# A change to a kernel

A Trainium2 kernel in raw Bass for eight cores. Each change is traced through the code before it is run; then its result is given, and at the end why.

## The inputs

From the reference program:

~~~python
D_MODEL = 1024
BATCH = 4
SEQ = 8192
DEPTH = 1
DEC_BATCH = 32
DEC_SEQ = 4
PAST_LEN = 16384
D_MIX = D_MODEL
D_LRU = D_MIX // 2
N_LRU_BLOCKS = 8
LRU_BLOCK = D_LRU // N_LRU_BLOCKS
CONV_WIDTH = 4
LRU_C = 8.0
D_ATTN = D_MIX - D_LRU
N_HEADS = 8
HEAD_DIM = D_ATTN // N_HEADS
DILATED_PATTERNS = ((128, 1), (512, 4), (2048, 16))
MAX_WINDOW = max(w for w, _ in DILATED_PATTERNS)
Q_BLOCK = 128
D_FF = -(-8 * D_MODEL // (3 * 256)) * 256
D_IN = 2 * D_LRU + 3 * D_ATTN
RMS_EPS = 1e-6
def setup_inputs(seed: int = 0) -> dict:
    key = jax.random.key(seed)
    ks = jax.random.split(key, 24)
    f32 = jnp.float32
    w_buf = min(MAX_WINDOW, PAST_LEN)
    nrm = lambda k, shape, s: jax.random.normal(k, shape, f32) * s
    u_a = jax.random.uniform(ks[10], (DEPTH, D_LRU), f32, minval=0.9, maxval=0.999)
    a_base = u_a ** (1.0 / LRU_C)
    lam = jnp.log(a_base) - jnp.log1p(-a_base)
    return {
        'x_prompt': nrm(ks[0], (BATCH, SEQ, D_MODEL), 1.0),
        'x_sample': nrm(ks[1], (DEC_BATCH, DEC_SEQ, D_MODEL), 1.0),
        'state_conv': nrm(ks[2], (DEPTH, DEC_BATCH, CONV_WIDTH - 1, D_LRU), 1.0),
        'state_lru': nrm(ks[3], (DEPTH, DEC_BATCH, D_LRU), 0.5),
        'cache_k': nrm(ks[4], (DEPTH, DEC_BATCH, w_buf, N_HEADS, HEAD_DIM), 1.0),
        'cache_v': nrm(ks[5], (DEPTH, DEC_BATCH, w_buf, N_HEADS, HEAD_DIM), 1.0),
        'norm_mix': 1.0 + nrm(ks[6], (DEPTH, D_MODEL), 0.01),
        'w_in': nrm(ks[7], (DEPTH, D_MODEL, D_IN), D_MODEL ** -0.5),
        'conv_w': nrm(ks[8], (DEPTH, CONV_WIDTH, D_LRU), CONV_WIDTH ** -0.5),
        'conv_b': nrm(ks[9], (DEPTH, D_LRU), 0.01),
        'lru_w_a': nrm(ks[11], (DEPTH, N_LRU_BLOCKS, LRU_BLOCK, LRU_BLOCK), LRU_BLOCK ** -0.5),
        'lru_b_a': nrm(ks[12], (DEPTH, D_LRU), 0.01),
        'lru_w_x': nrm(ks[13], (DEPTH, N_LRU_BLOCKS, LRU_BLOCK, LRU_BLOCK), LRU_BLOCK ** -0.5),
        'lru_b_x': nrm(ks[14], (DEPTH, D_LRU), 0.01),
        'lru_lambda': lam,
        'out_norm_lru': 1.0 + nrm(ks[15], (DEPTH, D_LRU), 0.01),
        'out_norm_attn': 1.0 + nrm(ks[16], (DEPTH, D_ATTN), 0.01),
        'w_out': nrm(ks[17], (DEPTH, D_MIX, D_MODEL), D_MIX ** -0.5),
        'norm_ffn': 1.0 + nrm(ks[18], (DEPTH, D_MODEL), 0.01),
        'w_gate': nrm(ks[19], (DEPTH, D_MODEL, D_FF), D_MODEL ** -0.5),
        'w_up': nrm(ks[20], (DEPTH, D_MODEL, D_FF), D_MODEL ** -0.5),
        'w_down': nrm(ks[21], (DEPTH, D_FF, D_MODEL), D_FF ** -0.5),
        'norm_final': 1.0 + nrm(ks[22], (D_MODEL,), 0.01),
    }
~~~

## The kernel

This version passes the check below. Parts that the changes do not touch are left out, as marked.

~~~python
from contextlib import ExitStack
import numpy as np
import ml_dtypes
import concourse.bass as bass
import concourse.mybir as mybir
from concourse.bass_utils import run_bass_kernel_spmd
F32 = mybir.dt.float32
BF16 = mybir.dt.bfloat16
AF = mybir.ActivationFunctionType
ALU = mybir.AluOpType
D = 1024
DL = 512
NH = 8
DH = 64
DFF = 2816
NFF = 22
DIN = 2560
TOK = 4096
SUB = 512
HALO = 4096
KVH = 2048
EPS = 1e-6
VW = NH * 65
VR = 4 * 192
SMP = 16
RING = 8
STEP = 88
UNITS = 7
NU = 4 * UNITS
TILES1 = [(0, 0), (1, 0), (1, 1), (2, 1), (2, 2), (3, 2), (3, 3), (4, 3)]
PIECES = [("kv", kc) for kc in range(8)] + [("gq", kc) for kc in range(8)] + [("wo", kc) for kc in range(8)]
# ... lines 32 to 34 left out
    def __init__(self, sem, step, known):
        self.sem = sem
        self.step = step
        self.known = known
        self.seen = {}
    def on(self, *event):
        assert event not in self.seen, event
        self.seen[event] = self.step * (len(self.seen) + 1)
        return self.sem, self.step
    def at(self, *event):
        return self.sem, (1 if self.known is None else self.known[event])
# ... lines 46 to 96 left out
def emit(nc, known):
    def din(name, shape, dt=F32):
        return nc.dram_tensor(name, list(shape), dt, kind="ExternalInput").ap()
    def dout(name, shape, dt=F32):
        return nc.dram_tensor(name, list(shape), dt, kind="ExternalOutput").ap()
    def dscr(name, shape, dt=BF16):
        return nc.dram_tensor(name, list(shape), dt, kind="Internal").ap()
# ... lines 104 to 150 left out
    def sig(name, step=1):
        sigs[name] = Sig(st.enter_context(nc.semaphore(name)), step, known and known[name])
        return sigs[name]
    def slots(name, n):
        return [sig("%s_%d" % (name, i), 16) for i in range(n)]
    with st:
        def sb(name, shape, dt=F32):
            return st.enter_context(nc.sbuf_tensor(name, list(shape), dt))
        psum = st.enter_context(nc.psum_tensor("psum", [128, 4096], F32))
        def bank(b, n=1):
            return psum[:, b * 512:(b + n) * 512]
        def bankb(b):
            return psum[:, b * 512:(b + 1) * 512].bitcast(BF16)
# ... lines 164 to 202 left out
        def view(mem, off, shape, dt=F32):
            n = int(np.prod(shape[1:]))
            size = 4 if dt == F32 else 2
            v = mem[:, off // 2:(off + n * size) // 2]
            if dt == F32:
                v = v.bitcast(F32)
            if len(shape) == 3:
                v = v.rearrange("p (a b) -> p a b", b=shape[2])
            elif len(shape) == 4:
                v = v.rearrange("p (a b c) -> p a b c", b=shape[2], c=shape[3])
            return v
# ... lines 214 to 218 left out
        E = [view(mem_g, 38912 + 2048 * i, [128, 1024], BF16) for i in range(3)]
# ... lines 220 to 242 left out
        ylru = view(mem_q, 12288, [128, 4, SUB], BF16)
        sg = [view(mem_q, 8192 + 2048 * i, [128, SUB]) for i in range(2)]
        u_odd = view(mem_q, 0, [128, 4, SUB + 3])
        mem_x = sb("mem_x", [128, 8192 // 2], BF16)
# ... lines 247 to 294 left out
        dve_gates, act_gates, pe_gates = sig("dve_gates"), sig("act_gates"), sig("pe_gates")
        pe_att, act_att, dve_att = sig("pe_att"), sig("act_att"), sig("dve_att")
        pool_sq = sig("pool_sq")
        pe_mix, act_mix, pool_mix, dve_mix = sig("pe_mix"), sig("act_mix"), sig("pool_mix"), sig("dve_mix")
        pe_ffn, act_ffn, pool_ffn, dve_ffn = sig("pe_ffn"), sig("act_ffn"), sig("pool_ffn"), sig("dve_ffn")
        pe_smp, act_smp, dve_smp = sig("pe_smp"), sig("act_smp"), sig("dve_smp")
        block = st.enter_context(nc.Block())
        def tokens(n):
            return (16, 1, 16) if n == SMP else (128, 4, SUB)
        def P(n):
            return 4 * (n % 2)
        def Q(n):
            return 4 - 4 * (n % 2)
        def u_of(n):
            return u_odd if n < 8 and n % 2 else u_main
        def tmp_of(n, c):
            return halo_t[c] if n < 8 else u_main[:, c, 3:3 + SUB]
        def xslot(n, blk):
            return blk % 2 if n <= 8 else 0
        def window(kind, j):
            return j % 2 + (2 if kind == "v" else 0)
        def gbank(n, i):
            return i % 4 if n < 8 else P(n) + i % 2
        def evac_by_act(n, kind):
            return kind in "ugs" or (kind == "v" and n != SMP)
        def tile_is(i):
            n, k = 8 + i // STEP, i % STEP
            return 0 <= i and k < 86 and not (n == SMP and k < 20)
        def tile_used(i):
            n, k = 8 + i // STEP, i % STEP
            if k < 12:
                return pe_proj.at(n + 1, "ugq"[k // 4], k % 4)
            if k < 16:
                return pe_proj.at(n + 1, "k", k - 12) if n + 1 < 12 else pe_proj.at(n + 1, "w", 0 if n + 1 == SMP else 3)
            if k < 20:
                return pe_proj.at(n + 1, "s", 3) if n + 1 == SMP else pe_proj.at(n + 1, "v", 3)
            if k < 64:
                return pe_ffn.at(n, "gu"[k % 2], (k - 20) // 2)
            return pe_ffn.at(n, "d", k - 64)
        def slot_of(n, k):
            return (STEP * (n - 8) + k) % RING
        def arrived(n, k):
            return ring_in[slot_of(n, k)].at(n, k)
        def sp_setup(sp):
            def one(out, in_):
                sp.dma_start(out=out, in_=in_).then_inc(*const_in.on(len(const_in.seen)))
            def few(out, in_):
                sp.dma_start(out=out, in_=in_, allow_slow_non_contiguous=True).then_inc(*const_in.on(len(const_in.seen)))
# ... lines 343 to 389 left out
        def sp_V(sp, n):
            for i in range(4):
                sp.wait_ge(*v_out[i].at(n))
            if n == 4:
                sp.wait_ge(*pool_w.at(NP1 - 1))
            if n >= 9:
                sp.wait_ge(*pe_att.at(n - 1, "pv", NU - 1))
            row = (n - 4) * SUB
            sp.dma_start(out=Vr[:, n % 5, :], in_=Vscr[row:row + SUB, :].rearrange("(p r) c -> p (r c)", r=4)).then_inc(*vr_in[n % 5].on(n))
# ... lines 399 to 413 left out
        def sp_res(sp, n, blk):
            bs, nb, NT = tokens(n)
            if blk >= 2:
                sp.wait_ge(*dve_mix.at(n, "x1", blk - 2, 1, 0))
            elif n == 8:
                sp.wait_ge(*pe_proj.at(8, "v", 3))
            else:
                sp.wait_ge(*pe_ffn.at(n - 1, "d", 21))
            src = x_smp[0:16, :] if n == SMP else xs[n * SUB + blk:(n + 1) * SUB:4, :]
            sp.dma_start(out=xres[blk % 2][0:bs], in_=src).then_inc(*xres_in[blk % 2].on(n, blk))
        def sp_y(sp, n, blk):
            bs, nb, NT = tokens(n)
            dst = o_ys[0:16, :] if n == SMP else o_y[(n - 8) * SUB + blk:(n - 7) * SUB:4, :]
            sp.wait_ge(*dve_ffn.at(n, "y", blk))
            sp.dma_start(out=dst, in_=y_st[blk % 2][0:bs]).then_inc(*y_out[blk % 2].on(n, blk))
        def sp_AC(sp, n):
# ... lines 430 to 463 left out
        def sp_DB(sp, n):
            if n == 7:
                return
            if n == 8:
                sp.wait_ge(*wd_out.at(NFF - 1))
            for k in range(64, 86):
                sp_tile(sp, n, k)
# ... lines 471 to 510 left out
        def tbank(n, blk):
            return 6 + blk % 2 if n <= 8 else Q(n) + 2
# ... lines 513 to 530 left out
        def pe_groups(pe, n, first, end):
            bs, nb, NT = tokens(n)
            every = groups(n)
            for i in range(first, min(end, len(every))):
                kind, j = every[i]
                pb = gbank(n, i)
                deep = 4 if n < 8 else 2
                if i == 0:
                    pe.wait_ge(*dve_norm.at(n, "xnT", nb - 1))
                if i >= deep:
                    was, wj = every[i - deep]
                    if evac_by_act(n, was):
                        pe.wait_ge(*act_proj.at(n, was, wj))
                    if not evac_by_act(n, was) or (was == "v" and n >= 12):
                        pe.wait_ge(*dve_proj.at(n, was, wj))
                elif 0 < n <= 8:
                    was, wj = groups(n - 1)[len(groups(n - 1)) - 4 + i]
                    pe.wait_ge(*act_proj.at(n - 1, was, wj))
                elif n > 8 and i == 0:
                    pe.wait_ge(*act_att.at(n - 1, "exp", NU - 1))
                if n <= 8:
                    w = wres
                    if i == 0 and n == 0:
                        pe.wait_ge(*dve_setup.at("u", 6))
                        pe.wait_ge(*act_setup.at("u", 7))
                    if n == 4 and i == 4:
                        pe.wait_ge(*pool_w.at(7))
                    if n == 8 and i == 4:
                        pe.wait_ge(*pool_w.at(15))
                else:
                    w = ring
                if kind in "vws":
                    k = 12 if kind == "w" else 16
                    if n > 8 and (kind == "w" or (kind == "v" and j == 0)):
                        for t in range(k, k + 4):
                            pe.wait_ge(*arrived(n - 1, t))
                    k0 = k if n <= 8 else slot_of(n - 1, k)
                    rows = slice(4 * j, 4 * j + 4) if kind == "s" else slice(j * bs, (j + 1) * bs)
                    m_rows = 4 if kind == "s" else bs
                    for kc in range(8):
                        m = pe.matmul(bank(pb)[0:m_rows, :].rearrange("p (c d) -> p c d", c=4), lhsT=xnT[:, kc, rows], rhs=w[:, k0:k0 + 4, kc, :],
                                      start=(kc == 0), stop=(kc == 7))
                else:
                    k = 4 * "ugqk".index(kind) + j
                    if n > 8:
                        pe.wait_ge(*arrived(n - 1, k))
                    k0 = k if n <= 8 else slot_of(n - 1, k)
                    for kc in range(8):
                        m = pe.matmul(bank(pb)[:, 0:NT], lhsT=w[:, k0, kc, :], rhs=xnT[:, kc, 0:NT], start=(kc == 0), stop=(kc == 7))
                m.then_inc(*pe_proj.on(n, kind, j))
        def gate_bank(n, x):
            return (4 if n < 8 else P(n)) + x
        def pe_gate(pe, n, c):
            src = s_ucb[:, c, :] if n == SMP else ucb[c % 2]
            NT = tokens(n)[2]
# ... lines 586 to 599 left out
        def pe_scores(pe, n, g):
            c, u = g // UNITS, g % UNITS
            b0 = P(n - 1)
            if g == 0:
                pe.wait_ge(*dve_proj.at(n, "k", 3))
                if n > 8:
                    pe.wait_ge(*dve_ffn.at(n - 1, "h", NFF - 1))
            else:
                pe.wait_ge(*act_att.at(n, "exp", g - 1))
            for i in range(4):
                for e in range(2):
                    qh = qT[e * 64:e * 64 + 64, c, :]
                    out = bank(b0 + e)[:, i * 128:(i + 1) * 128]
                    if u < 2:
                        kb, qb = TILES1[4 * u + i]
# ... lines 615 to 623 left out
        def pe_values(pe, n, g):
            c, u = g // UNITS, g % UNITS
            b0 = P(n - 1) + 2
            if g == 0:
                for kb in range(5):
# ... lines 629 to 634 left out
            for i in range(4):
                for e in range(2):
                    ob = bank(b0 + e)
                    hs = c * 192 + e * 64
                    ex = E[g % 3][:, e * 512 + i * 128:e * 512 + (i + 1) * 128]
                    if u < 2:
                        kb, qb = TILES1[4 * u + i]
                        m = pe.matmul(ob.rearrange("p (r t) -> p r t", r=4)[:, :, 32 * qb:32 * qb + 32], lhsT=V1[:, (4 * n + kb - 1) % 5, hs:hs + 128],
                                      rhs=ex.rearrange("p (r t) -> p r t", r=4), start=(u == 0 and i == 0), stop=False, skip_group_check=True)
                    else:
                        r, kb = (u - 2, i + 1) if u < 6 else (i, 0)
                        m = pe.matmul(ob[:, r * 128:(r + 1) * 128], lhsT=Vr[:, (n - 4 + kb) % 5, r * VR + hs:r * VR + hs + 128],
                                      rhs=ex, start=False, stop=(u == 6 and i == 3), skip_group_check=True)
            m.then_inc(*pe_att.on(n, "pv", g))
        def pe_ssq(pe, n):
            bs, nb, NT = tokens(n)
            sq = bank(Q(n) + 3)
            pe.wait_ge(*pool_sq.at(n, "l", 3))
            pe.wait_ge(*pool_sq.at(n, "a", 3))
            for blk in range(nb):
                ts = slice(blk * bs, (blk + 1) * bs)
                for z, src in ((0, ysl), (1, ysa)):
                    for c in range(4):
                        m = pe.matmul(sq[0:bs, 2 * blk + z:2 * blk + z + 1], lhsT=src[:, c, ts], rhs=ones_b[:, 0:1], start=(blk == 0 and z == 0 and c == 0),
                                      stop=(blk == nb - 1 and z == 1 and c == 3), skip_group_check=True)
            m.then_inc(*pe_mix.on(n, "ssq"))
        def pe_out(pe, n, blk):
            bs, nb, NT = tokens(n)
            ts = slice(blk * bs, (blk + 1) * bs)
            if blk == 0:
                pe.wait_ge(*dve_gates.at(n, "ylru", 3))
                if n == SMP:
                    pe.wait_ge(*dve_smp.at("head", 7))
                else:
                    pe.wait_ge(*dve_att.at(n, "y", 3, 1))
                if n == 8:
                    pe.wait_ge(*pool_w.at(NP1 - 1))
                    pe.wait_ge(*dve_gates.at(8, "w", 3))
                    pe.wait_ge(*dve_norm.at(9, "xnT", 3))
                else:
                    pe.wait_ge(*dve_ffn.at(n - 1, "add", 1, 3))
            for h in range(2):
                if blk > 0:
                    pe.wait_ge(*dve_mix.at(n, "x1", blk - 1, h, 1))
                for z, y in ((0, ylru), (1, yatt)):
                    for c in range(4):
                        m = pe.matmul(bank(P(n) + 2 * h + z)[0:bs, :], lhsT=y[:, c, ts], rhs=w_out_bf[:, 4 * z + c, h * 512:(h + 1) * 512], start=(c == 0), stop=(c == 3))
                    m.then_inc(*pe_mix.on(n, "out", blk, h, z))
        def pe_T2(pe, n, blk):
            bs, nb, NT = tokens(n)
            pv = bankb(Q(n) + 2)
            pe.wait_ge(*dve_mix.at(n, "xnb", blk))
            if blk > 0:
                pe.wait_ge(*dve_mix.at(n, "x2T", blk - 1))
            for kc in range(8):
                m = pe.transpose(pv[:, kc * 128:kc * 128 + bs], c_xnb[blk % 2][0:bs, kc * 128:(kc + 1) * 128], ident_b[0:bs, 0:bs])
            m.then_inc(*pe_mix.on(n, "xT", blk))
        def pe_AC(pe, n):
            if n == SMP:
                pe_ssq(pe, n)
                pe_out(pe, n, 0)
                pe_T2(pe, n, 0)
                return
            m = n + 1
            pe_groups(pe, m, 0, 2)
            pe_ssq(pe, n)
            pe_out(pe, n, 0)
            pe_groups(pe, m, 2, 4)
            pe_out(pe, n, 1)
            pe_T2(pe, n, 0)
            pe_groups(pe, m, 4, 6)
            pe_out(pe, n, 2)
            pe_T2(pe, n, 1)
            pe_groups(pe, m, 6, 8)
            pe_out(pe, n, 3)
            pe_groups(pe, m, 8, 10)
            pe_T2(pe, n, 2)
            pe_groups(pe, m, 10, 13)
            pe_T2(pe, n, 3)
            pe_groups(pe, m, 13, 99)
        def pe_GU(pe, n):
            NT = tokens(n)[2]
            if n >= 8:
                pe.wait_ge(*dve_mix.at(n, "x2T", tokens(n)[1] - 1))
            for f in range(NFF):
                if n >= 8:
                    b0 = P(n) + 2 * (f % 2)
                    for w, wait in (("g", act_ffn), ("u", dve_ffn)):
                        k = 20 + 2 * f + (w == "u")
                        pe.wait_ge(*arrived(n, k))
                        if f >= 2:
                            (pe.wait_ge(*act_ffn.at(n, "sg", f - 2)) if w == "g" else pe.wait_ge(*dve_ffn.at(n, "h", f - 2)))
                        for kc in range(8):
                            m = pe.matmul(bank(b0 + (w == "u"))[:, 0:NT], lhsT=ring[:, slot_of(n, k), kc, :], rhs=xn2T[:, kc, 0:NT], start=(kc == 0), stop=(kc == 7))
                        m.then_inc(*pe_ffn.on(n, w, f))
                if f in (3, 5, 7, 9) and n + 1 <= SMP:
                    pe_gate(pe, n + 1, (f - 3) // 2)
                if f in (8, 12, 16, 20) and n + 2 <= SMP and (f - 8) // 4 < tokens(n + 2)[1]:
                    pe_T(pe, n + 2, (f - 8) // 4)
        def pe_down(pe, n, j):
            bs, nb, NT = tokens(n)
            i, p, f = j // 2, j // NFF, j % NFF
            k = 64 + i
            if f % 2 == 0:
                pe.wait_ge(*arrived(n, k))
            if p == 0:
                pe.wait_ge(*dve_ffn.at(n, "h", f))
            if j == 0 and n + 1 <= SMP:
                pe.wait_ge(*dve_gates.at(n + 1, "w", 3))
                if n + 2 <= SMP:
                    pe.wait_ge(*dve_norm.at(n + 2, "xnT", tokens(n + 2)[1] - 1))
            wd = ring[:, slot_of(n, k), :, :].rearrange("p a b -> p (a b)")
            for blk in range(nb):
                if j == NFF:
                    pe.wait_ge(*dve_ffn.at(n, "add", 0, blk))
                m = pe.matmul(bank(Q(n) + blk)[0:bs, :], lhsT=hmid[:, f, blk * bs:(blk + 1) * bs], rhs=wd[:, (f % 2) * 512:(f % 2 + 1) * 512],
                              start=(f == 0), stop=(f == NFF - 1))
            if f % 2 == 1:
                m.then_inc(*pe_ffn.on(n, "d", i))
        def lead(g):
            return 12 + 4 * (g // UNITS) + (20 * (g - g // UNITS) + 23) // 24
        def pe_DB(pe, n):
            if n == SMP:
                for j in range(2 * NFF):
                    pe_down(pe, n, j)
                return
            if n + 1 == SMP:
                for q in range(4):
                    for j in range(11 * q, 11 * q + 4):
                        pe_down(pe, n, j)
                    pe_smp_keys(pe, q)
                    for j in range(11 * q + 4, 11 * q + 7):
                        pe_down(pe, n, j)
                    pe_smp_scores(pe, q)
                    for j in range(11 * q + 7, 11 * q + 11):
                        pe_down(pe, n, j)
                    pe_smp_values(pe, q)
                pe.wait_ge(*dve_smp.at("rz"))
                pe.matmul(bank(4)[0:64, 0:128], lhsT=ones_f[64:65, 0:64], rhs=s_rz[64:65, 0:128], start=True, stop=True).then_inc(*pe_smp.on("one"))
                return
            done = 0
            if n >= 8:
                for done in range(4):
                    pe_down(pe, n, done)
                done = 4
            pe_scores(pe, n + 1, 0)
            for g in range(NU):
                if n >= 8:
                    while done < lead(g):
                        pe_down(pe, n, done)
                        done += 1
                if g + 1 < NU:
                    pe_scores(pe, n + 1, g + 1)
                pe_values(pe, n + 1, g)
        def pe_smp_keys(pe, q):
            for j in range(8):
                pe.wait_ge(*ck_in[j].at(q))
                if j > 0:
                    pe.wait_ge(*act_smp.at(q, "kT", j - 1))
                elif q > 0:
                    pe.wait_ge(*act_smp.at(q - 1, "kT", 7))
                else:
                    pe.wait_ge(*dve_ffn.at(15, "h", NFF - 1))
                for c in range(4):
                    m = pe.transpose(bank(6)[:, c * 128:(c + 1) * 128], kc_f[:, j, c * 128:(c + 1) * 128], ident_f[:])
                m.then_inc(*pe_smp.on(q, "kT", j))
        def pe_smp_scores(pe, q):
            pe.wait_ge(*act_smp.at(q, "kT", 7))
            if q > 0:
                pe.wait_ge(*act_smp.at(q - 1, "E", 1))
            else:
                pe.wait_ge(*dve_proj.at(SMP, "k", 3))
            for j in range(8):
                for h in range(NH):
                    c, po, par = h // 2, (h % 2) * 64, h % 2
                    col = (j * 4 + h // 2) * 4
                    pe.matmul(bank(4 + par)[:, col:col + 4], lhsT=KTc[po:po + 64, j, c, :], rhs=qT[po:po + 64, c, q * 4:(q + 1) * 4], start=True, stop=True)
            for h in range(NH):
                c, po, par = h // 2, (h % 2) * 64, h % 2
                col = (32 + h // 2) * 4
                m = pe.matmul(bank(4 + par)[0:4, col:col + 4], lhsT=kT_s[po:po + 64, c, q * 4:(q + 1) * 4], rhs=qT[po:po + 64, c, q * 4:(q + 1) * 4], start=True, stop=True)
            m.then_inc(*pe_smp.on(q, "qk"))
        def pe_smp_values(pe, q):
# ... lines 818 to 831 left out
        def tensor_program(pe):
# ... lines 833 to 849 left out
            pe.wait_ge(*dve_smp.at("lst", 3))
            pe.wait_ge(*dve_ffn.at(SMP, "add", 1, 0))
            for c in range(4):
                cs = slice(c * 128, (c + 1) * 128)
# ... lines 854 to 858 left out
        def act_sq_x(act, n, blk):
            bs, nb, NT = tokens(n)
            act.wait_ge(*xa_in[xslot(n, blk)].at(n, blk))
            if blk >= 2:
                act.wait_ge(*pe_xT.at(n, blk - 2))
                act.wait_ge(*pool_rstd.at(n, "r", blk - 1))
            elif 0 < n <= 9:
                act.wait_ge(*pe_xT.at(n - 1, blk + 2))
                act.wait_ge(*dve_norm.at(n - 1, "xnb", 3))
            elif n > 9:
                act.wait_ge(*pe_mix.at(n - 2, "ssq"))
                act.wait_ge(*dve_norm.at(n - 1, "xnb", 3))
            act.activation(out=xnb[blk % 2][0:bs], in_=xa[xslot(n, blk)][0:bs], func=AF.Square, accum_out=ssq_x[0:bs, blk:blk + 1]).then_inc(*act_ssq.on(n, "ssq", blk))
        def act_groups(act, n, kinds):
            bs, nb, NT = tokens(n)
            every = groups(n)
            for i, (kind, j) in enumerate(every):
# ... lines 876 to 879 left out
                if kind == "u":
                    if n == SMP:
                        act.activation(out=u_s[:, j, :, 3:7], in_=bank(pb)[:, 0:16].rearrange("p (s t) -> p s t", t=4), func=AF.Copy).then_inc(*act_proj.on(n, kind, j))
                        continue
                    if n >= 9:
                        act.wait_ge(*dve_gates.at(n - 1, "bx", 3))
                    elif n >= 2:
                        act.wait_ge(*dve_gates.at(n - 2, "carry"))
                    act.activation(out=u_of(n)[:, j, 3:3 + SUB], in_=bank(pb)[:, 0:SUB], func=AF.Copy).then_inc(*act_proj.on(n, kind, j))
                elif kind == "g":
                    if n == 8:
                        act.wait_ge(*dve_gates.at(7, "carry"))
                    elif j == 0:
                        act.wait_ge(*dve_gates.at(n - 1, "ylru", 3))
                    act.activation(out=gg[:, j, 0:NT], in_=bank(pb)[:, 0:NT], func=AF.Gelu_apprx_tanh).then_inc(*act_proj.on(n, kind, j))
                elif kind == "v":
                    if n > 4:
# ... lines 897 to 900 left out
                    act.activation(out=V1[:, (4 * n + j) % 5, :].rearrange("p (c t d) -> p c t d", t=3, d=64)[:, :, 0::2, :],
                                   in_=bank(pb).rearrange("p (c t d) -> p c t d", t=2, d=64), func=AF.Copy).then_inc(*act_proj.on(n, kind, j))
                elif kind == "s":
                    act.wait_ge(*pool_w.at("ones"))
                    act.activation(out=vN[0:4, j, :].rearrange("p (h d) -> p h d", d=65)[:, :, 0:64],
                                   in_=bank(pb)[0:4, :].rearrange("p (h d) -> p h d", d=64), func=AF.Copy).then_inc(*act_proj.on(n, kind, j))
        def act_ucb(act, n, c):
            act.wait_ge(*dve_gates.at(n, "conv", c))
            if n == SMP:
                act.activation(out=s_ucb[:, c, :], in_=s_uc[:, c, :], func=AF.Copy).then_inc(*act_gates.on(n, "ucb", c))
                return
            if c >= 2:
                act.wait_ge(*pe_gates.at(n, "x", c - 2))
            elif 0 < n <= 8:
                act.wait_ge(*pe_gates.at(n - 1, "x", c + 2))
            elif n > 8:
                act.wait_ge(*dve_att.at(n - 1, "y", 3, 1))
            act.activation(out=ucb[c % 2], in_=wu[:, c, :], func=AF.Copy).then_inc(*act_gates.on(n, "ucb", c))
        def act_tanh(act, n, c):
            NT = tokens(n)[2]
            za, zx = bank(gate_bank(n, 0))[:, 0:NT], bank(gate_bank(n, 1))[:, 0:NT]
            th = s_rr[:, c, :] if n == SMP else thr[:, c, :]
            act.wait_ge(*pe_gates.at(n, "a", c))
            if 0 < n < SMP:
                act.wait_ge(*dve_gates.at(n - 1, "scan", c))
            act.activation(out=th, in_=za, func=AF.Tanh, bias=b_a[:, c:c + 1], scale=0.5).then_inc(*act_gates.on(n, "r", c))
            act.wait_ge(*pe_gates.at(n, "x", c))
            act.activation(out=zx, in_=zx, func=AF.Tanh, bias=b_x[:, c:c + 1], scale=0.5).then_inc(*act_gates.on(n, "i", c))
        def act_decay(act, n, c):
            a = s_rr[:, c, :] if n == SMP else thr[:, c, :]
            t = s_tmp[:, c, :] if n == SMP else tmp_of(n, c)
            act.wait_ge(*act_gates.at(n, "r", c))
            act.activation(out=a, in_=a, func=AF.Exp, scale=cvec[:, c:c + 1], bias=cvec[:, c:c + 1]).then_inc(*act_gates.on(n, "a", c))
            act.wait_ge(*act_gates.at(n, "a", c))
            if 0 < n < 8:
                act.wait_ge(*dve_gates.at(n - 1, "bx", c))
            elif 8 <= n < SMP:
                act.wait_ge(*dve_gates.at(n, "carry"))
            act.activation(out=t, in_=a, func=AF.Square).then_inc(*act_gates.on(n, "sq", c))
        def act_root(act, n, c):
            t = s_tmp[:, c, :] if n == SMP else tmp_of(n, c)
            act.wait_ge(*act_gates.at(n, "sq", c))
            act.activation(out=t, in_=t, func=AF.Sqrt, scale=-0.25, bias=quarter_t[:, 0:1]).then_inc(*act_gates.on(n, "root", c))
        def act_halo(act, n):
            act_ucb(act, n, 0)
            act_sq_x(act, n + 1, 0)
            act_ucb(act, n, 1)
            act_tanh(act, n, 0)
            act_decay(act, n, 0)
            act_sq_x(act, n + 1, 1)
            act_ucb(act, n, 2)
            act_tanh(act, n, 1)
            act_decay(act, n, 1)
            act_sq_x(act, n + 1, 2)
            act_ucb(act, n, 3)
            act_tanh(act, n, 2)
            act_decay(act, n, 2)
            act_sq_x(act, n + 1, 3)
            act_tanh(act, n, 3)
            act_decay(act, n, 3)
            act.preload_act_table_set("sqrt_and_others")
            for c in range(4):
                act_root(act, n, c)
            if n < 7:
                act.preload_act_table_set("exp_and_others")
            else:
                act.preload_act_table_set("gelu_apprx_tanh_and_others")
            act_groups(act, n + 1, groups(n + 1))
        def act_out_y(act, n, blk):
            bs, nb, NT = tokens(n)
            act.wait_ge(*dve_ffn.at(n, "add", 1, blk))
            if blk >= 2:
                act.wait_ge(*y_out[blk % 2].at(n, blk - 2))
            act.activation(out=y_st[blk % 2][0:bs], in_=x1[0:bs, blk, :], func=AF.Square, accum_out=ssq_y[0:bs, blk:blk + 1]).then_inc(*act_ffn.on(n, "ssq", blk))
        def act_sq_m(act, n, blk):
            bs, nb, NT = tokens(n)
            act.wait_ge(*dve_mix.at(n, "x1", blk, 1, 1))
            if blk >= 2:
                act.wait_ge(*pe_mix.at(n, "xT", blk - 2))
            act.activation(out=c_xnb[blk % 2][0:bs], in_=x1[0:bs, blk, :], func=AF.Square, accum_out=ssq_m[0:bs, blk:blk + 1]).then_inc(*act_mix.on(n, "ssq", blk))
        def act_AC(act, n):
            if n == SMP:
                for blk in range(4):
                    act_out_y(act, n - 1, blk)
                act_sq_m(act, n, 0)
                return
            m = n + 1
            old = n > 8
            act.preload_act_table_set("gelu_apprx_tanh_and_others")
            act_groups(act, m, [("u", 0)])
            if old:
                act_out_y(act, n - 1, 0)
            act_groups(act, m, [("u", 1)])
            if old:
                act_out_y(act, n - 1, 1)
            act_groups(act, m, [("u", 2)])
            if old:
                act_out_y(act, n - 1, 2)
            act_sq_m(act, n, 0)
            act_groups(act, m, [("u", 3), ("g", 0)])
            if old:
                act_out_y(act, n - 1, 3)
            act_sq_m(act, n, 1)
            act_groups(act, m, [("g", 1)])
            act_sq_m(act, n, 2)
            act_groups(act, m, [("g", 2), ("g", 3)])
            act_sq_m(act, n, 3)
            act_groups(act, m, [g for g in groups(m) if g[0] in ("v", "s") and evac_by_act(m, g[0])])
        def act_GU(act, n):
            NT = tokens(n)[2]
            act.preload_act_table_set("silu_and_others")
            for f in range(NFF):
                if n >= 8:
                    act.wait_ge(*pe_ffn.at(n, "g", f))
                    if f >= 2:
                        act.wait_ge(*dve_ffn.at(n, "h", f - 2))
                    act.activation(out=sg[f % 2][:, 0:NT], in_=bank(P(n) + 2 * (f % 2))[:, 0:NT], func=AF.Silu).then_inc(*act_ffn.on(n, "sg", f))
                if n + 1 <= SMP:
                    if f in (4, 6, 8, 10):
                        act_tanh(act, n + 1, (f - 4) // 2)
                    if f in (2, 4, 6, 8):
                        act_ucb(act, n + 1, (f - 2) // 2)
                if f in (5, 9, 13, 17) and n + 2 <= SMP and (f - 5) // 4 < tokens(n + 2)[1]:
                    act_sq_x(act, n + 2, (f - 5) // 4)
        def act_heads(act, n, c):
            act.wait_ge(*pe_att.at(n, "pv", UNITS * c + 6))
            if c >= 2:
                act.wait_ge(*dve_att.at(n, "y", c - 2, 1))
            for e in range(2):
                act.activation(out=rden[c % 2][e * 64:e * 64 + 64, :], in_=bank(P(n - 1) + 2 + e)[64 - e * 64:128 - e * 64, :], func=AF.Ln).then_inc(*act_att.on(n, "ln", c, e))
            act.wait_ge(*act_att.at(n, "ln", c, 1))
            act.activation(out=rden[c % 2], in_=rden[c % 2], func=AF.Exp, scale=-1.0).then_inc(*act_att.on(n, "rden", c))
        def act_DB(act, n):
            m = n + 1
            if n == SMP:
                return
            act.preload_act_table_set("natural_log_exp_and_others")
            for c in range(4):
                act_decay(act, m, c)
            act.preload_act_table_set("sqrt_and_others")
            for c in range(4):
                act_root(act, m, c)
            act.preload_act_table_set("natural_log_exp_and_others")
            if m == SMP:
                for q in range(4):
                    act_cache(act, q)
                return
            for g in range(NU):
                act.wait_ge(*pe_att.at(m, "qk", g))
                if g >= 3:
                    act.wait_ge(*pe_att.at(m, "pv", g - 3))
                act.activation(out=E[g % 3], in_=bank(P(n), 2), func=AF.Exp, scale=0.125).then_inc(*act_att.on(m, "exp", g))
                if g % UNITS == 0 and g > 0:
                    act_heads(act, m, g // UNITS - 1)
            act_heads(act, m, 3)
        def act_cache(act, q):
            for j in range(8):
                act.wait_ge(*pe_smp.at(q, "kT", j))
                if q > 0:
                    act.wait_ge(*pe_smp.at(q - 1, "qk"))
                act.activation(out=KTc[:, j, :, :], in_=bank(6).rearrange("p (c k) -> p c k", k=128), func=AF.Copy).then_inc(*act_smp.on(q, "kT", j))
            for par in range(2):
                act.wait_ge(*pe_smp.at(q, "qk"))
                if q > 0:
                    act.wait_ge(*pe_smp.at(q - 1, "pv"))
                act.activation(out=Es[:, par * 144:(par + 1) * 144], in_=bank(4 + par)[:, 0:144], func=AF.Exp, scale=0.125).then_inc(*act_smp.on(q, "E", par))
        @block.scalar
        def scalar_program(act):
            act.preload_act_table_set("natural_log_exp_and_others")
            act.wait_ge(*gmix_in.at(0))
            act.wait_ge(*ust_in.at(7))
            for kc in (1, 3, 5, 7):
                act.activation(out=wres[:, 0:4, kc, :], in_=ust[kc].rearrange("p (c d) -> p c d", c=4), func=AF.Copy, scale=g_mix[:, kc:kc + 1]).then_inc(*act_setup.on("u", kc))
            act.wait_ge(*const_in.at("all"))
            act.activation(out=cvec[:], in_=lam[:], func=AF.Exp, scale=-1.0).then_inc(*act_setup.on("el"))
            act.wait_ge(*act_setup.at("el"))
            act.wait_ge(*dve_setup.at("consts"))
            act.activation(out=cvec[:], in_=cvec[:], func=AF.Ln, bias=one_t[:, 0:1], scale=1.0).then_inc(*act_setup.on("softplus"))
            for blk in range(4):
                act_sq_x(act, 0, blk)
            act.preload_act_table_set("exp_and_others")
            act_groups(act, 0, groups(0))
            act.wait_ge(*dve_setup.at("cvec"))
            for n in range(8):
                act_halo(act, n)
            act_GU(act, 7)
            act_DB(act, 7)
            for n in range(8, SMP + 1):
                act_AC(act, n)
                act_GU(act, n)
                act_DB(act, n)
            act_out_y(act, SMP, 0)
            act.wait_ge(*pe_smp.at("states"))
            act.activation(out=o1[0:12], in_=bank(0)[0:12, :], func=AF.Copy).then_inc(*act_smp.on("o1"))
            act.activation(out=o3[0:3], in_=bank(2)[0:3, :], func=AF.Copy).then_inc(*act_smp.on("o3"))
        def dve_xnb(dve, n, blk):
            bs, nb, NT = tokens(n)
            dve.wait_ge(*pool_rstd.at(n, "r", blk))
            dve.tensor_scalar(out=xnb[blk % 2][0:bs], in0=xa[xslot(n, blk)][0:bs], scalar1=rstd_x[0:bs, blk:blk + 1], scalar2=None, op0=ALU.mult).then_inc(*dve_norm.on(n, "xnb", blk))
        def dve_xnT(dve, n, blk):
            bs, nb, NT = tokens(n)
            dve.wait_ge(*pe_xT.at(n, blk))
            if blk == 0 and n > 0:
                last = groups(n - 1)[-1]
                dve.wait_ge(*pe_proj.at(n - 1, *last))
            dve.tensor_copy(out=xnT[:, :, blk * bs:(blk + 1) * bs],
                            in_=bankb(tbank(n, blk)).rearrange("p (k t) -> p k t", t=128)[:, :, 0:bs]).then_inc(*dve_norm.on(n, "xnT", blk))
        def dve_groups(dve, n, kinds):
            bs, nb, NT = tokens(n)
            every = groups(n)
            for i, (kind, j) in enumerate(every):
                if (kind, j) not in kinds:
                    continue
                pb = gbank(n, i)
                if kind == "q":
                    dve.wait_ge(*pe_proj.at(n, kind, j))
                    if n == SMP:
# ... lines 1118 to 1162 left out
        def dve_carry(dve, n):
            dve.wait_ge(*dve_gates.at(n, "conv", 3))
            dve.tensor_copy(out=u_of(n + 1)[:, :, 0:3], in_=u_of(n)[:, :, SUB:SUB + 3]).then_inc(*dve_gates.on(n, "carry"))
        def dve_w(dve, n, c):
            NT = tokens(n)[2]
            w = s_uc[:, c, :] if n == SMP else wu[:, c, :]
            dve.wait_ge(*act_gates.at(n, "i", c))
            dve.scalar_tensor_tensor(out=w, in0=bank(gate_bank(n, 1))[:, 0:NT], scalar=1.0, in1=w, op0=ALU.add, op1=ALU.mult).then_inc(*dve_gates.on(n, "w", c))
# ... lines 1171 to 1218 left out
        def dve_add(dve, n, p):
            bs, nb, NT = tokens(n)
            dve.wait_ge(*pe_ffn.at(n, "d", 11 * p + 10))
            for blk in range(nb):
                xh = x1[0:bs, blk, p * 512:(p + 1) * 512]
                dve.tensor_tensor(out=xh, in0=bank(Q(n) + blk)[0:bs, :], in1=xh, op=ALU.add).then_inc(*dve_ffn.on(n, "add", p, blk))
        def dve_y(dve, n, blk):
            bs, nb, NT = tokens(n)
            dve.wait_ge(*pool_ffn.at(n, "r", blk))
            dve.scalar_tensor_tensor(out=y_st[blk % 2][0:bs], in0=x1[0:bs, blk, :], scalar=rstd_y[0:bs, blk:blk + 1], in1=gfin[0:bs],
                                     op0=ALU.mult, op1=ALU.mult).then_inc(*dve_ffn.on(n, "y", blk))
        def dve_ms(dve, n):
            bs, nb, NT = tokens(n)
            dve.wait_ge(*pe_mix.at(n, "ssq"))
            if n > 8:
                dve.wait_ge(*dve_mix.at(n - 1, "x1", 3, 1, 1))
            dve.tensor_scalar(out=ms_mix[0:bs, 0:2 * nb], in0=bank(Q(n) + 3)[0:bs, 0:2 * nb], scalar1=1.0 / DL, scalar2=EPS, op0=ALU.mult, op1=ALU.add).then_inc(*dve_mix.on(n, "ms"))
        def dve_x1(dve, n, blk):
            bs, nb, NT = tokens(n)
            if blk == 0:
                dve.wait_ge(*pool_mix.at(n, "r2"))
            if n > 8 and blk < 4:
                dve.wait_ge(*dve_ffn.at(n - 1, "y", blk if n < SMP else 3))
            dve.wait_ge(*xres_in[blk % 2].at(n, blk))
            for h in range(2):
                hs = slice(h * 512, (h + 1) * 512)
                dve.wait_ge(*pe_mix.at(n, "out", blk, h, 0))
                dve.scalar_tensor_tensor(out=x1[0:bs, blk, hs], in0=bank(P(n) + 2 * h)[0:bs, :], scalar=rstd_mix[0:bs, 2 * blk:2 * blk + 1], in1=xres[blk % 2][0:bs, hs],
                                         op0=ALU.mult, op1=ALU.add).then_inc(*dve_mix.on(n, "x1", blk, h, 0))
                dve.wait_ge(*pe_mix.at(n, "out", blk, h, 1))
                dve.wait_ge(*dve_mix.at(n, "x1", blk, h, 0))
                dve.scalar_tensor_tensor(out=x1[0:bs, blk, hs], in0=bank(P(n) + 2 * h + 1)[0:bs, :], scalar=rstd_mix[0:bs, 2 * blk + 1:2 * blk + 2], in1=x1[0:bs, blk, hs],
                                         op0=ALU.mult, op1=ALU.add).then_inc(*dve_mix.on(n, "x1", blk, h, 1))
        def dve_xnb2(dve, n, blk):
            bs, nb, NT = tokens(n)
            dve.wait_ge(*pool_mix.at(n, "r3", blk))
            dve.tensor_scalar(out=c_xnb[blk % 2][0:bs], in0=x1[0:bs, blk, :], scalar1=rstd_m[0:bs, blk:blk + 1], scalar2=None, op0=ALU.mult).then_inc(*dve_mix.on(n, "xnb", blk))
        def dve_x2T(dve, n, blk):
            bs, nb, NT = tokens(n)
            dve.wait_ge(*pe_mix.at(n, "xT", blk))
            dve.tensor_copy(out=xn2T[:, :, blk * bs:(blk + 1) * bs],
                            in_=bankb(Q(n) + 2).rearrange("p (k t) -> p k t", t=128)[:, :, 0:bs]).then_inc(*dve_mix.on(n, "x2T", blk))
        def dve_AC(dve, n):
            if n > 8:
                dve_add(dve, n - 1, 1)
            dve_ms(dve, n)
            if n == SMP:
                for blk in range(4):
                    dve_y(dve, n - 1, blk)
                dve_x1(dve, n, 0)
                dve_xnb2(dve, n, 0)
                dve_x2T(dve, n, 0)
                return
            m = n + 1
            old = n > 8
            if old:
                dve_y(dve, n - 1, 0)
            dve_x1(dve, n, 0)
            if old:
                dve_y(dve, n - 1, 1)
            dve_xnb2(dve, n, 0)
            dve_x1(dve, n, 1)
            dve_x2T(dve, n, 0)
            if old:
                dve_y(dve, n - 1, 2)
            dve_xnb2(dve, n, 1)
            dve_x1(dve, n, 2)
            dve_x2T(dve, n, 1)
            if old:
                dve_y(dve, n - 1, 3)
            dve_xnb2(dve, n, 2)
            dve_x1(dve, n, 3)
            dve_groups(dve, m, [("q", 0), ("q", 1)])
            dve_xnb2(dve, n, 3)
            dve_x2T(dve, n, 2)
            dve_groups(dve, m, [("q", 2), ("q", 3), ("k", 0)])
            dve_x2T(dve, n, 3)
            dve_groups(dve, m, [g for g in groups(m) if g[0] in "kwv" and g != ("k", 0)])
        def dve_GU(dve, n):
            NT = tokens(n)[2]
            for f in range(NFF):
                if n >= 8:
                    b0 = P(n) + 2 * (f % 2)
                    dve.wait_ge(*act_ffn.at(n, "sg", f))
                    dve.wait_ge(*pe_ffn.at(n, "u", f))
                    dve.tensor_tensor(out=hmid[:, f, 0:NT], in0=sg[f % 2][:, 0:NT], in1=bank(b0 + 1)[:, 0:NT], op=ALU.mult).then_inc(*dve_ffn.on(n, "h", f))
                if n + 1 <= SMP:
                    if f in (4, 6, 8, 10):
                        dve_w(dve, n + 1, (f - 4) // 2)
                    if f in (0, 2, 4, 6):
                        dve_conv(dve, n + 1, f // 2)
                    if f == 7 and n + 1 < SMP:
                        dve_carry(dve, n + 1)
                if n + 2 <= SMP:
                    if f in (6, 10, 14, 18) and (f - 6) // 4 < tokens(n + 2)[1]:
                        dve_xnb(dve, n + 2, (f - 6) // 4)
                    if f in (9, 13, 17, 21) and (f - 9) // 4 < tokens(n + 2)[1]:
                        dve_xnT(dve, n + 2, (f - 9) // 4)
        def dve_heads(dve, n, c):
            dve.wait_ge(*act_att.at(n, "rden", c))
            for e in range(2):
                po = slice(e * 64, e * 64 + 64)
                dve.tensor_tensor(out=yatt[po, c, :], in0=bank(P(n - 1) + 2 + e)[po, :], in1=rden[c % 2][po, :], op=ALU.mult).then_inc(*dve_att.on(n, "y", c, e))
        def dve_mask(dve, n, g):
            u = g % UNITS
            dve.wait_ge(*act_att.at(n, "exp", g))
            if u < 2:
                e4 = E[g % 3].rearrange("p (a q) -> p a q", q=256)
                m = dve.tensor_tensor(out=e4, in0=e4, in1=m1[:, :].unsqueeze(1).to_broadcast([128, 4, 256]), op=ALU.mult)
            elif u < 6:
                e2 = E[g % 3].rearrange("p (a q) -> p a q", q=512)
                m = dve.tensor_tensor(out=e2, in0=e2, in1=mxa[:, :].unsqueeze(1).to_broadcast([128, 2, 512]), op=ALU.mult)
            else:
                e8 = E[g % 3].rearrange("p (a q) -> p a q", q=128)
                m = dve.tensor_tensor(out=e8, in0=e8, in1=mxf[:, :].unsqueeze(1).to_broadcast([128, 8, 128]), op=ALU.mult)
            m.then_inc(*dve_att.on(n, "mask", g))
        def dve_DB(dve, n):
            m = n + 1
            if n == SMP:
                dve_add(dve, n, 0)
                return
            if m == SMP:
                for c in range(4):
                    dve_scan(dve, m, c)
                for q in range(4):
                    dve_smp_q(dve, q)
                    if q == 1:
                        dve_add(dve, n, 0)
                dve_smp_end(dve)
                return
            dve_scan(dve, m, 0)
            for g in range(NU):
                dve_mask(dve, m, g)
                if g in (2, 4, 9):
                    dve_scan(dve, m, (2, 4, 9).index(g) + 1)
                if g % UNITS == 0 and g > 0:
                    dve_heads(dve, m, g // UNITS - 1)
                if n >= 8 and lead(g) < NFF <= lead(g + 1):
                    dve_add(dve, n, 0)
            dve_heads(dve, m, 3)
        def dve_smp_q(dve, q):
            for j in range(8):
                dve.wait_ge(*cvv_in[j].at(q))
                if q > 0:
                    dve.wait_ge(*pe_smp.at(q - 1, "pv"))
                dve.tensor_copy(out=vcs[:, j, :].rearrange("p (h d) -> p h d", d=65)[:, :, 0:64],
                                in_=vc_f[:, j, :].rearrange("p (h d) -> p h d", d=64)).then_inc(*dve_smp.on(q, "vc", j))
            for par in range(2):
                dve.wait_ge(*act_smp.at(q, "E", par))
                for j in range(9):
                    np_ = 4 if j == 8 else 128
                    o0 = par * 144 + j * 16
                    m = dve.tensor_tensor(out=Es[0:np_, o0:o0 + 16].rearrange("p (h q) -> p h q", q=4),
                                          in0=Es[0:np_, o0:o0 + 16].rearrange("p (h q) -> p h q", q=4),
                                          in1=msmp[0:np_, j * 4:(j + 1) * 4].unsqueeze(1).to_broadcast([np_, 4, 4]), op=ALU.mult)
                m.then_inc(*dve_smp.on(q, "E", par))
        def dve_smp_end(dve):
            dve.wait_ge(*pe_smp.at(3, "pv"))
# ... lines 1377 to 1429 left out
        def pool_x(pool, n, blk):
            bs = tokens(n)[0]
            pool.wait_ge(*act_ssq.at(n, "ssq", blk))
            if n > 0 and blk == 0:
                pool.wait_ge(*dve_norm.at(n - 1, "xnb", 3))
            r = rstd_x[0:bs, blk:blk + 1]
            pool.tensor_scalar(out=r, in0=ssq_x[0:bs, blk:blk + 1], scalar1=1.0 / D, scalar2=EPS, op0=ALU.mult, op1=ALU.add).then_inc(*pool_rstd.on(n, "ms", blk))
            pool.wait_ge(*pool_rstd.at(n, "ms", blk))
            pool.tensor_tensor(out=r, in0=r, in1=mhalf[0:bs, 0:1], op=ALU.pow).then_inc(*pool_rstd.on(n, "r", blk))
        def pool_y(pool, n, blk):
            bs = tokens(n)[0]
            r = rstd_y[0:bs, blk:blk + 1]
            pool.wait_ge(*act_ffn.at(n, "ssq", blk))
            pool.tensor_scalar(out=r, in0=ssq_y[0:bs, blk:blk + 1], scalar1=1.0 / D, scalar2=EPS, op0=ALU.mult, op1=ALU.add).then_inc(*pool_ffn.on(n, "ms", blk))
            pool.wait_ge(*pool_ffn.at(n, "ms", blk))
            pool.tensor_tensor(out=r, in0=r, in1=mhalf[0:bs, 0:1], op=ALU.pow).then_inc(*pool_ffn.on(n, "r", blk))
        def pool_m(pool, n, blk):
            bs = tokens(n)[0]
            r = rstd_m[0:bs, blk:blk + 1]
            pool.wait_ge(*act_mix.at(n, "ssq", blk))
            pool.tensor_scalar(out=r, in0=ssq_m[0:bs, blk:blk + 1], scalar1=1.0 / D, scalar2=EPS, op0=ALU.mult, op1=ALU.add).then_inc(*pool_mix.on(n, "ms", blk))
            pool.wait_ge(*pool_mix.at(n, "ms", blk))
            pool.tensor_tensor(out=r, in0=r, in1=mhalf[0:bs, 0:1], op=ALU.pow).then_inc(*pool_mix.on(n, "r3", blk))
# ... lines 1453 to 1533 left out
        def pool_GU(pool, n):
            if n + 2 <= SMP:
                for blk in range(tokens(n + 2)[1]):
                    pool_x(pool, n + 2, blk)
        def pool_DB(pool, n):
# ... lines 1539 to 1541 left out
            NT = tokens(m)[2]
# ... lines 1543 to 1615 left out
def build_nc():
    counts = emit(bass.Bass("TRN2", target_bir_lowering=False), None)
    nc = bass.Bass("TRN2", target_bir_lowering=False)
    emit(nc, counts)
    return nc
_NC_CACHE = {}
def kernel(**inputs):
# ... lines 1623 to 1658 left out
    R = res.results
# ... lines 1660 to 1686 left out
~~~

## The check

Each version is built for the chip and then run in the instruction-level simulator with its race detector on. The run must end, and the outputs must be finite and agree with the reference within bounds. A version can fail by a data race, a semaphore race, a deadlock, NaN or inf, wrong values, a read of memory that it has not written, or a refusal by the build. The simulator fills memory that was never written with NaN and refuses most reads of bytes that still belong to an earlier tile.

## Change 1, to the kernel above

~~~diff
--- before.py
+++ after.py
@@ -712,18 +712,24 @@
             pe_groups(pe, m, 10, 13)
             pe_T2(pe, n, 3)
             pe_groups(pe, m, 13, 99)
+        def ffn_bank(n, f):
+            return (P(n), P(n) + 2)[f % 2] if f < 12 else (P(n), P(n) + 2, Q(n))[f % 3]
+        def ffn_was(f):
+            return f - 2 if f < 14 else f - 3
         def pe_GU(pe, n):
             NT = tokens(n)[2]
             if n >= 8:
                 pe.wait_ge(*dve_mix.at(n, "x2T", tokens(n)[1] - 1))
             for f in range(NFF):
                 if n >= 8:
-                    b0 = P(n) + 2 * (f % 2)
+                    b0 = ffn_bank(n, f)
                     for w, wait in (("g", act_ffn), ("u", dve_ffn)):
                         k = 20 + 2 * f + (w == "u")
                         pe.wait_ge(*arrived(n, k))
                         if f >= 2:
-                            (pe.wait_ge(*act_ffn.at(n, "sg", f - 2)) if w == "g" else pe.wait_ge(*dve_ffn.at(n, "h", f - 2)))
+                            (pe.wait_ge(*act_ffn.at(n, "sg", ffn_was(f))) if w == "g" else pe.wait_ge(*dve_ffn.at(n, "h", ffn_was(f))))
+                        if f == 14 and n + 1 <= SMP:
+                            pe.wait_ge(*dve_gates.at(n + 1, "w", 3))
                         for kc in range(8):
                             m = pe.matmul(bank(b0 + (w == "u"))[:, 0:NT], lhsT=ring[:, slot_of(n, k), kc, :], rhs=xn2T[:, kc, 0:NT], start=(kc == 0), stop=(kc == 7))
                         m.then_inc(*pe_ffn.on(n, w, f))
@@ -739,6 +745,9 @@
                 pe.wait_ge(*arrived(n, k))
             if p == 0:
                 pe.wait_ge(*dve_ffn.at(n, "h", f))
+            if j == 0:
+                pe.wait_ge(*act_ffn.at(n, "sg", 20))
+                pe.wait_ge(*dve_ffn.at(n, "h", 20))
             if j == 0 and n + 1 <= SMP:
                 pe.wait_ge(*dve_gates.at(n + 1, "w", 3))
                 if n + 2 <= SMP:
@@ -1014,7 +1023,7 @@
                     act.wait_ge(*pe_ffn.at(n, "g", f))
                     if f >= 2:
                         act.wait_ge(*dve_ffn.at(n, "h", f - 2))
-                    act.activation(out=sg[f % 2][:, 0:NT], in_=bank(P(n) + 2 * (f % 2))[:, 0:NT], func=AF.Silu).then_inc(*act_ffn.on(n, "sg", f))
+                    act.activation(out=sg[f % 2][:, 0:NT], in_=bank(ffn_bank(n, f))[:, 0:NT], func=AF.Silu).then_inc(*act_ffn.on(n, "sg", f))
                 if n + 1 <= SMP:
                     if f in (4, 6, 8, 10):
                         act_tanh(act, n + 1, (f - 4) // 2)
@@ -1022,6 +1031,16 @@
                         act_ucb(act, n + 1, (f - 2) // 2)
                 if f in (5, 9, 13, 17) and n + 2 <= SMP and (f - 5) // 4 < tokens(n + 2)[1]:
                     act_sq_x(act, n + 2, (f - 5) // 4)
+                if f == 11 and n + 1 <= SMP:
+                    act.preload_act_table_set("exp_and_others")
+                    for c in range(4):
+                        act_decay(act, n + 1, c)
+                    act.preload_act_table_set("silu_and_others")
+                if f == 16 and n + 1 <= SMP:
+                    act.preload_act_table_set("sqrt_and_others")
+                    for c in range(4):
+                        act_root(act, n + 1, c)
+                    act.preload_act_table_set("silu_and_others")
         def act_heads(act, n, c):
             act.wait_ge(*pe_att.at(n, "pv", UNITS * c + 6))
             if c >= 2:
@@ -1034,12 +1053,6 @@
             m = n + 1
             if n == SMP:
                 return
-            act.preload_act_table_set("natural_log_exp_and_others")
-            for c in range(4):
-                act_decay(act, m, c)
-            act.preload_act_table_set("sqrt_and_others")
-            for c in range(4):
-                act_root(act, m, c)
             act.preload_act_table_set("natural_log_exp_and_others")
             if m == SMP:
                 for q in range(4):
@@ -1298,7 +1311,7 @@
             NT = tokens(n)[2]
             for f in range(NFF):
                 if n >= 8:
-                    b0 = P(n) + 2 * (f % 2)
+                    b0 = ffn_bank(n, f)
                     dve.wait_ge(*act_ffn.at(n, "sg", f))
                     dve.wait_ge(*pe_ffn.at(n, "u", f))
                     dve.tensor_tensor(out=hmid[:, f, 0:NT], in0=sg[f % 2][:, 0:NT], in1=bank(b0 + 1)[:, 0:NT], op=ALU.mult).then_inc(*dve_ffn.on(n, "h", f))
~~~

### Trace

1. The diff, in order.
   - New `ffn_bank` and `ffn_was`. Below f=12 the pairs are P(n) and P(n)+2. From f=12 a third pair, Q(n) and Q(n)+1, joins.
   - `pe_GU`: the output bank, the back waits, and a new wait on `dve_gates` "w" 3 at f=14.
   - `pe_down`: two waits at j=0, "sg" 20 and "h" 20.
   - `act_GU`: the Silu input bank; `act_decay` moved to f=11 and `act_root` to f=16, with table loads. They touch `thr`, `u_main`, `s_rr`, `s_tmp` and `act_gates`.
   - `act_DB`: the same calls and two table loads removed.
   - `dve_GU`: the `b0` bank.

2. Bank rotation by hand, for n=8 (P=0, Q=4).
   - f=10 uses 0, f=11 uses 2, f=12 uses 0, f=13 uses 2, f=14 uses 4, f=15 uses 0, f=16 uses 2, f=17 uses 4, f=18 uses 0, f=19 uses 2, f=20 uses 4, f=21 uses 0.
   - Previous tenant by `ffn_was`: 12→10 (bank 0), 13→11 (bank 2), 15→12 (0), 16→13 (2), 17→14 (4), 18→15, 19→16, 20→17, 21→18. Every one is the same bank.
   - f=14 gives 11, which is only a harmless extra wait, since the Q pair has no earlier FFN tenant.
   - The "g" matmul waits for "sg" of that tenant, the only reader of the g bank. "u" waits for "h", the only reader of the u bank. The three engines call the same `ffn_bank`, so writer and readers agree.
   - `sg[f % 2]` still has two slots, and `dve_ffn.at(n, "h", f - 2)` in `act_GU` still guards them.

3. Who else uses Q(n) and Q(n)+1 while `pe_GU` runs?
   - `gate_bank(n+1, x)` is P(n+1)+x = Q(n)+x, so tile n+1's gates lie in exactly these two banks. They are issued at PE f=3, 5, 7, 9.
   - Their readers are `act_tanh` ("r" from x=0, "i" from x=1) and `dve_w`, which reads x=1.
   - PE at f=14 waits for "w" 3. `dve_w` c=3 waited for `act_gates` "i" 3, whose count on that semaphore lies past "r" 3. All gate readers are therefore done. The wait sits before the matmuls of both "g" and "u".
   - `pe_T` for n+2 writes `tbank` = Q(n+2)+2 = Q(n)+2, a different bank. By the Trainium skill's PSUM page, accesses to different banks do not collide.
   - `pe_groups(n+1)` used Q(n)+i%2 earlier; the gates already overwrote those banks in the old order too. `pe_gate` is partly left out.

4. `pe_down` writes Q(n)+blk for blk 0 to 3. Are the last FFN readers of Q done?
   - Last tenants of Q are f=17 and f=20. j=0 waits for `act_ffn` "sg" 20 and `dve_ffn` "h" 20, and those counts cover 17.
   - Banks Q+2 and Q+3 see no new tenant. This closes before the first down matmul.

5. The end of the P banks: f=21 now sits in P, P+1 (it was P+2, P+3), f=19 in P+2, P+3.
   - `pe_scores(n+1, 0)` writes P(n), P(n)+1 and waits for "h" 21. "h" 21 itself waited for "sg" 21, so both readers are past. `pe_values` comes later on the same queue.
   - For n=15, `pe_smp_keys` q=0 waits for `dve_ffn.at(15, "h", NFF - 1)` and writes bank 6; scores in banks 4 and 5 follow it.

6. The sample tile, n=16: P=0, Q=4, and the f=14 "w" wait is skipped. There are no gates of tile 17, so nothing is missing there.
   - Banks 4 and 5 were last used in `pe_DB(15)`: scores in 4 and 5, then the "one" matmul in bank 4. The old code wrote bank 4 at down time but, with nb=1, never bank 5. So is bank 5 free at f=14?
   - Its visible reader is `act_cache`'s Exp for par=1. `dve_smp_q` waits for `act_smp` "E" 1 at q=3. `dve_smp_end`, which follows it on the queue, begins by waiting for "pv" of q=3, and `pe_out(16, 0)` waits for `dve_smp` "head" 7 before anything of `pe_GU(16)` issues.
   - `pe_GU(16)` also waits for "x2T", which DVE produces after `dve_smp_end` on its FIFO.
   - `pe_smp_values` and `dve_smp_end` are partly left out; any DVE read there lies before "x2T".

7. `act_decay(n+1, c)` at f=11.
   - Its first wait, `act_gates` "r" c: `act_tanh` c=3 is issued at f=10, so all four are earlier on the same queue. `thr` was guarded by "scan" of the preceding tile inside `act_tanh`.
   - Square writes `u_main[:, c, 3:515]`. Do the convolution or the carry still need it? `dve_carry` reads columns 512 to 514. The wait `dve_gates.at(n, "carry")` remains inside `act_decay`, and carry waited for "conv" 3. This covers tiles 8 to 15.
   - Tile 16 has no carry, and writes `s_tmp`. If `dve_conv` used that as scratch, "conv" → "ucb" → gate → "r" orders it, provided the partly omitted `pe_gate` waits for "ucb". The placing of `s_tmp` is left out.

8. Does the earlier position make a cycle?
   - ACT at f=11 needs carry of n+1, issued at DVE f=7 after "h" 7 and "conv" 3 (DVE f=6). "h" 7 needs "sg" 7, already issued. "conv" c precedes "ucb" c on the other side.
   - PE at f=14 needs "w" 3 (DVE f=10, needing "i" 3 from ACT f=10) and "h" 11. ACT f=12 needs PE f=12, which needs "sg" 10 and "h" 10.
   - Every arrow points to a smaller f, so no cycle appears.
   - At n=7 the FFN part is skipped, yet f still runs 0 to 21. Decay for tile 8 waits for carry 8, which `dve_GU(7)` gives if `vector_program` calls it; that call is left out. The old `act_DB(7)` needed the same event.

9. `act_root` at f=16 reads what Square wrote, with the "sq" wait kept.
   - Event numbering on `act_gates`: "ucb" ends at f=8, "r" and "i" at f=10, then decay, then root. That is the same sequence as before, so no value on the semaphore moves.
   - Later consumers in `dve_scan` (partly left out) can only find the events sooner.
   - `u_main` is next overwritten by `act_groups(n+2)` "u", which waits for "bx" 3 of tile n+1.

10. Tables. Exp with Square runs under `exp_and_others`, the pairing `act_halo` uses; Sqrt under `sqrt_and_others`; `silu_and_others` is reloaded after each. Silu f=12 and f=17 therefore find their set.
   - All Tanh calls are finished at f=10. Square in `act_sq_x` at f=13 and f=17 runs under silu as before.
   - The Trainium skill warns that a function missing from the active set gives wrong values without a fault. No call falls under the wrong set here.
   - `act_DB` loads `natural_log_exp_and_others` before attention's Exp and Ln.

11. Operands: the new PSUM inputs are whole fp32 banks for ACT and DVE, each matmul within one bank, and the highest bank is 4+1 or 6+1. All are legal.

12. Weighing: no fault was found. The riskiest new access is the f=14 matmul into Q(n), closed by `pe.wait_ge(*dve_gates.at(n + 1, "w", 3))`. Next is Square into `u_main`, closed by the carry wait. What remains is unseen aliasing, chiefly of `s_tmp` during `pe_GU(15)`. The forecast is that the version passes.

Verdict before the run: it passes the check (chance of passing: 84 in 100).

### Result

The version passed the check. It also gave the right result on a Trainium2 chip.

## Why change 1 passed

A near version failed with a data race:

~~~text
PsumBankConflict: PSUM bank conflict (core 0): PE WRITE(psum) and the earlier Activation READ(psum) both use PSUM bank 4, partitions 0-31, and nothing orders them: the earlier instruction is Activation instruction #1084 and engine PE is only synchronized with Activation instructions through #1082.
Prior Instruction I-20579 : ACT Activation out=[dt.float32@mem_q_set+2048:[[4096, 128], [1, 512]]] in=[dt.float32@psum_set+2048:[[4096, 128], [1, 512]], 0, 1, 0] func=ActivationFunctionType.Silu  update:S[act_ffn]++1
[cut]
~~~

From that version to this one:

~~~diff
--- before.py
+++ after.py
@@ -746,4 +746,7 @@
             if p == 0:
                 pe.wait_ge(*dve_ffn.at(n, "h", f))
+            if j == 0:
+                pe.wait_ge(*act_ffn.at(n, "sg", 20))
+                pe.wait_ge(*dve_ffn.at(n, "h", 20))
             if j == 0 and n + 1 <= SMP:
                 pe.wait_ge(*dve_gates.at(n + 1, "w", 3))
~~~

The riskiest spot is the hand-over from the FFN to `pe_down`. From f=12 `ffn_bank` puts a third pair in Q(n) and Q(n)+1, and its last use is f=20, since 20 % 3 is 2. `pe_down` at j=0 writes `bank(Q(n) + blk)`. PE's own last back wait, at f=21, names f=18 (`ffn_was(21)`), so it leaves the readers of f=20 open. The added `pe.wait_ge(*act_ffn.at(n, "sg", 20))` and the "h" 20 wait close that.

The near version lacks exactly those lines. Its message names a PE write and a Silu read on bank 4, output at element 2048 of `mem_q`, which is `sg[0]`, so f is even. ACT's Silu at f=18, 19 and 20 stand in a row, matching "#1084" against "through #1082": likely f=20 after the f=18 wait.

The tile is likely 14. For n up to 13, the wait on `dve_norm` "xnT" 3 of n+2 follows "h" 21 on DVE and so orders it. For 14, tile 16 has one block, whose `dve_xnT` is issued at f=9.

The rule comes from the message, and the Trainium skill's PSUM page agrees: two engines on one bank and quadrant at once is a hardware error.

The other Q tenant, the gates, is closed by the "w" 3 wait at f=14.

The trace in hindsight. The forecast was right. Step 4 decided it: "j=0 waits for `act_ffn` "sg" 20 and `dve_ffn` "h" 20", the lines whose absence failed in the near run. The final step ranked the f=14 matmul as riskiest; no run shown removes its wait.

Step 8 is false in "Every arrow points to a smaller f": its own arrow "ACT f=12 needs PE f=12" has equal f, as does "w" 3 at DVE f=10 needing "i" 3 at ACT f=10. The equal-f arrows it lists run PE to ACT to DVE, so still no cycle. Step 11 is too wide in "whole fp32 banks": for tile 16 `NT` is 16, so ACT and DVE read 16 columns of each bank, which is just as legal.

Steps 3, 6, 7, 8 and 9 leaned on left-out lines, as they said. The pass settles the doubt about `s_tmp` for the simulator, and the chip run gave the right result.

To carry over. When a producer loop gains PSUM banks that the next phase also writes, compare the loop's last tenant of each bank with the last back wait. Check every tile, because a wait that covers it by accident may be missing for the final tiles.
